# Low-part split of weights on GPSIMD in smaller pieces, MLA softmax scale folded into the query-norm gains, shorter MLA max and output steps on VectorE

A Trainium2 kernel in raw Bass, reviewed for correctness before it was run.

## The reference

~~~python
import jax, jax.numpy as jnp
from jax import lax
import numpy as np
D_MODEL = 2048
BATCH = 1
SEQ = 512
DEPTH = 2
MIX_WIDTH = D_MODEL
EPS = 1e-6
BLOCK = 128
NEG = -1e30
SWA_WIDTH = MIX_WIDTH // 2
SWA_HEAD_DIM = 64
SWA_Q_HEADS = SWA_WIDTH // SWA_HEAD_DIM
SWA_KV_HEADS = 2
SWA_GROUP = SWA_Q_HEADS // SWA_KV_HEADS
WINDOW = 128
MLA_WIDTH = MIX_WIDTH - SWA_WIDTH
MLA_V_DIM = 128
MLA_HEADS = MLA_WIDTH // MLA_V_DIM
MLA_NOPE_DIM = 128
MLA_ROPE_DIM = 64
MLA_QK_DIM = MLA_NOPE_DIM + MLA_ROPE_DIM
Q_LORA_RANK = 384
KV_LORA_RANK = 256
ROPE_THETA = 10000.0
A_Q = SWA_Q_HEADS * SWA_HEAD_DIM
A_KV = SWA_KV_HEADS * SWA_HEAD_DIM
A_GATE = SWA_WIDTH
B_GATE = MLA_WIDTH
IN_WIDTH = A_Q + 2 * A_KV + A_GATE + Q_LORA_RANK + KV_LORA_RANK + MLA_ROPE_DIM + B_GATE
SPLIT_POINTS = (
    A_Q,
    A_Q + A_KV,
    A_Q + 2 * A_KV,
    A_Q + 2 * A_KV + A_GATE,
    A_Q + 2 * A_KV + A_GATE + Q_LORA_RANK,
    A_Q + 2 * A_KV + A_GATE + Q_LORA_RANK + KV_LORA_RANK,
    A_Q + 2 * A_KV + A_GATE + Q_LORA_RANK + KV_LORA_RANK + MLA_ROPE_DIM,
)
def rmsnorm(x, g):
    xf = x.astype(jnp.float32)
    y = xf * lax.rsqrt(jnp.mean(xf * xf, axis=-1, keepdims=True) + EPS) * g.astype(jnp.float32)
    return y.astype(x.dtype)
def rope(x, cos, sin):
    half = x.shape[-1] // 2
    x1, x2 = x[..., :half], x[..., half:]
    cos = cos.astype(x.dtype)
    sin = sin.astype(x.dtype)
    return jnp.concatenate([x1 * cos - x2 * sin, x2 * cos + x1 * sin], axis=-1)
def swa_attention(q, k, v, sinks):
    b, s = q.shape[0], q.shape[1]
    nb = s // BLOCK
    qb = q.reshape(b, nb, BLOCK, SWA_KV_HEADS, SWA_GROUP, SWA_HEAD_DIM)
    pad = ((0, 0), (BLOCK, 0), (0, 0), (0, 0))
    kp = jnp.pad(k, pad).reshape(b, nb + 1, BLOCK, SWA_KV_HEADS, SWA_HEAD_DIM)
    vp = jnp.pad(v, pad).reshape(b, nb + 1, BLOCK, SWA_KV_HEADS, SWA_HEAD_DIM)
    kk = jnp.concatenate([kp[:, :-1], kp[:, 1:]], axis=2)
    vv = jnp.concatenate([vp[:, :-1], vp[:, 1:]], axis=2)
    scores = jnp.einsum('bnqhgd,bnkhd->bnhgqk', qb, kk).astype(jnp.float32) * (SWA_HEAD_DIM ** -0.5)
    qi = jnp.arange(BLOCK)[:, None]
    ki = jnp.arange(2 * BLOCK)[None, :]
    delta = BLOCK + qi - ki
    key_pos = (jnp.arange(nb)[:, None] - 1) * BLOCK + jnp.arange(2 * BLOCK)[None, :]
    valid = ((delta >= 0) & (delta < WINDOW))[None] & (key_pos >= 0)[:, None, :]
    slopes = jnp.exp2(-8.0 * jnp.arange(1, SWA_Q_HEADS + 1, dtype=jnp.float32) / SWA_Q_HEADS)
    slopes = slopes.reshape(SWA_KV_HEADS, SWA_GROUP)
    alibi = -slopes[:, :, None, None] * delta.astype(jnp.float32)[None, None]
    scores = jnp.where(valid[None, :, None, None], scores + alibi, NEG)
    sink = sinks.astype(jnp.float32).reshape(SWA_KV_HEADS, SWA_GROUP, 1, 1)
    sink = jnp.broadcast_to(sink, scores.shape[:-1] + (1,))
    probs = jax.nn.softmax(jnp.concatenate([scores, sink], axis=-1), axis=-1)[..., :-1]
    out = jnp.einsum('bnhgqk,bnkhd->bnqhgd', probs.astype(v.dtype), vv)
    return out.reshape(b, s, SWA_WIDTH)
def mla_attention(c_q, c_kv, k_rope, q_a_g, kv_a_g, w_q_b, w_kv_b, cos, sin):
    b, s = c_q.shape[0], c_q.shape[1]
    q = (rmsnorm(c_q, q_a_g) @ w_q_b).reshape(b, s, MLA_HEADS, MLA_QK_DIM)
    q_nope = q[..., :MLA_NOPE_DIM]
    q_rope = rope(q[..., MLA_NOPE_DIM:], cos[:, None, :], sin[:, None, :])
    kv = (rmsnorm(c_kv, kv_a_g) @ w_kv_b).reshape(b, s, MLA_HEADS, MLA_NOPE_DIM + MLA_V_DIM)
    k_nope = kv[..., :MLA_NOPE_DIM]
    v = kv[..., MLA_NOPE_DIM:]
    k_r = rope(k_rope, cos, sin)
    nb = s // BLOCK
    qn_b = q_nope.reshape(b, nb, BLOCK, MLA_HEADS, MLA_NOPE_DIM).transpose(1, 0, 2, 3, 4)
    qr_b = q_rope.reshape(b, nb, BLOCK, MLA_HEADS, MLA_ROPE_DIM).transpose(1, 0, 2, 3, 4)
    key_pos = jnp.arange(s)
    scale = MLA_QK_DIM ** -0.5
    def one_block(args):
        qn, qr, i = args
        sc = (jnp.einsum('bqhd,bkhd->bhqk', qn, k_nope)
              + jnp.einsum('bqhd,bkd->bhqk', qr, k_r)).astype(jnp.float32) * scale
        q_pos = i * BLOCK + jnp.arange(BLOCK)
        mask = key_pos[None, :] <= q_pos[:, None]
        p = jax.nn.softmax(jnp.where(mask, sc, NEG), axis=-1)
        return jnp.einsum('bhqk,bkhd->bqhd', p.astype(v.dtype), v)
    out = lax.map(one_block, (qn_b, qr_b, jnp.arange(nb)))
    return out.transpose(1, 0, 2, 3, 4).reshape(b, s, MLA_WIDTH)
def first_inputs(seed: int = 0) -> dict:
    key = jax.random.key(seed)
    ks = jax.random.split(key, 11)
    f32 = jnp.float32
    x = jax.random.normal(ks[0], (BATCH, SEQ, D_MODEL), f32)
    attn_norm_g = 1.0 + 0.02 * jax.random.normal(ks[1], (DEPTH, D_MODEL), f32)
    w_in = jax.random.normal(ks[2], (DEPTH, D_MODEL, IN_WIDTH), f32) * D_MODEL ** -0.5
    swa_sinks = 0.5 * jax.random.normal(ks[3], (DEPTH, SWA_Q_HEADS), f32)
    q_a_norm_g = 1.0 + 0.02 * jax.random.normal(ks[4], (DEPTH, Q_LORA_RANK), f32)
    kv_a_norm_g = 1.0 + 0.02 * jax.random.normal(ks[5], (DEPTH, KV_LORA_RANK), f32)
    w_q_b = jax.random.normal(ks[6], (DEPTH, Q_LORA_RANK, MLA_HEADS * MLA_QK_DIM), f32) * Q_LORA_RANK ** -0.5
    w_kv_b = jax.random.normal(ks[7], (DEPTH, KV_LORA_RANK, MLA_HEADS * (MLA_NOPE_DIM + MLA_V_DIM)), f32) * KV_LORA_RANK ** -0.5
    w_out = jax.random.normal(ks[8], (DEPTH, MIX_WIDTH, D_MODEL), f32) * MIX_WIDTH ** -0.5
    final_norm_g = 1.0 + 0.02 * jax.random.normal(ks[9], (D_MODEL,), f32)
    return {"x": x, "attn_norm_g": attn_norm_g, "w_in": w_in, "swa_sinks": swa_sinks,
            "q_a_norm_g": q_a_norm_g, "kv_a_norm_g": kv_a_norm_g, "w_q_b": w_q_b,
            "w_kv_b": w_kv_b, "w_out": w_out, "final_norm_g": final_norm_g}
def first_block(x, attn_norm_g, w_in, swa_sinks, q_a_norm_g, kv_a_norm_g, w_q_b, w_kv_b, w_out, final_norm_g):
    b, s = x.shape[0], x.shape[1]
    pos = jnp.arange(s, dtype=jnp.float32)
    inv_freq = ROPE_THETA ** (-jnp.arange(0, MLA_ROPE_DIM, 2, dtype=jnp.float32) / MLA_ROPE_DIM)
    ang = pos[:, None] * inv_freq[None, :]
    cos, sin = jnp.cos(ang), jnp.sin(ang)
    for l in range(DEPTH):
        h = rmsnorm(x, attn_norm_g[l])
        proj = h @ w_in[l]
        qa, ka, va, ga, cq, ckv, kr, gb = jnp.split(proj, SPLIT_POINTS, axis=-1)
        ya = swa_attention(qa.reshape(b, s, SWA_Q_HEADS, SWA_HEAD_DIM),
                           ka.reshape(b, s, SWA_KV_HEADS, SWA_HEAD_DIM),
                           va.reshape(b, s, SWA_KV_HEADS, SWA_HEAD_DIM),
                           swa_sinks[l]) * jax.nn.silu(ga)
        yb = mla_attention(cq, ckv, kr, q_a_norm_g[l], kv_a_norm_g[l], w_q_b[l], w_kv_b[l],
                           cos, sin) * jax.nn.silu(gb)
        x = x + jnp.concatenate([ya, yb], axis=-1) @ w_out[l]
    return rmsnorm(x, final_norm_g)
DEPTH_2 = 1
N_META = 16
SB_HEADS = 8
SB_HEAD_DIM = D_MODEL // 16
SB_WIDTH = SB_HEADS * SB_HEAD_DIM
POOL_WINDOWS = (2, 4, 8, 16)
POOL_GROUPS = len(POOL_WINDOWS)
POOL_WIDTH = D_MODEL // 2
POOL_GROUP_DIM = POOL_WIDTH // POOL_GROUPS
Q_BLOCK = 128
RMS_EPS = 1e-6
IN_SIZES = (SB_WIDTH, SB_WIDTH, SB_WIDTH, SB_WIDTH, POOL_WIDTH, POOL_WIDTH, D_MODEL, D_MODEL)
IN_COLS = sum(IN_SIZES)
def rmsnorm_2(x, gain):
    xf = x.astype(jnp.float32)
    y = xf * lax.rsqrt(jnp.mean(xf * xf, axis=-1, keepdims=True) + RMS_EPS)
    return (y * gain.astype(jnp.float32)).astype(x.dtype)
def stick_breaking_block(q_blk, k_pre, v_pre, q0):
    nq = q_blk.shape[1]
    nk = k_pre.shape[1]
    z = jnp.einsum('bqhd,bkhd->bhqk', q_blk.astype(jnp.float32), k_pre.astype(jnp.float32)) * (SB_HEAD_DIM ** -0.5)
    qpos = q0 + jnp.arange(nq)
    kpos = jnp.arange(nk)
    causal = kpos[None, :] < qpos[:, None]
    log_1m_beta = jnp.where(causal, jax.nn.log_sigmoid(-z), 0.0)
    between = lax.cumsum(log_1m_beta, axis=3, reverse=True) - log_1m_beta
    a = jnp.where(causal, jnp.exp(jax.nn.log_sigmoid(z) + between), 0.0)
    o = jnp.einsum('bhqk,bkhd->bqhd', a, v_pre.astype(jnp.float32))
    return o
def stick_breaking_attention(q, k, v):
    L = q.shape[1]
    bounds = [(0, N_META)] + [(s, min(s + Q_BLOCK, L)) for s in range(N_META, L, Q_BLOCK)]
    outs = [stick_breaking_block(q[:, s:e], k[:, :e], v[:, :e], s) for (s, e) in bounds]
    return jnp.concatenate(outs, axis=1)
def multiscale_pool(u):
    L = u.shape[1]
    wmax = max(POOL_WINDOWS)
    c = jnp.cumsum(jnp.pad(u, ((0, 0), (wmax, 0), (0, 0))), axis=1)
    steps = jnp.arange(1, L + 1, dtype=jnp.float32)[None, :, None]
    outs = []
    for g, w in enumerate(POOL_WINDOWS):
        sl = slice(g * POOL_GROUP_DIM, (g + 1) * POOL_GROUP_DIM)
        win_sum = c[:, wmax:, sl] - c[:, wmax - w:wmax - w + L, sl]
        cnt = jnp.minimum(steps, float(w))
        outs.append(win_sum / cnt - u[:, :, sl])
    return jnp.stack(outs, axis=2)
def hybrid_layer(x, gain, w_in, pool_w, pool_scale, w_attn_up, w_pool_up, w_out):
    B, L, _ = x.shape
    h = rmsnorm_2(x, gain)
    zin = h @ w_in.astype(h.dtype)
    cuts = np.cumsum(IN_SIZES)[:-1].tolist()
    q, k, v, g_attn, u, g_pool, m_attn, m_pool = jnp.split(zin, cuts, axis=-1)
    q = q.reshape(B, L, SB_HEADS, SB_HEAD_DIM)
    k = k.reshape(B, L, SB_HEADS, SB_HEAD_DIM)
    v = v.reshape(B, L, SB_HEADS, SB_HEAD_DIM)
    o_attn = stick_breaking_attention(q, k, v).reshape(B, L, SB_WIDTH)
    o_attn = (o_attn * jax.nn.silu(g_attn.astype(jnp.float32))).astype(x.dtype)
    y_attn = o_attn @ w_attn_up.astype(x.dtype)
    pooled = multiscale_pool(u.astype(jnp.float32))
    mixed = jnp.einsum('blgc,gcd->blgd', pooled, pool_w.astype(jnp.float32)).reshape(B, L, POOL_WIDTH)
    o_pool = (mixed * pool_scale.astype(jnp.float32) * jax.nn.silu(g_pool.astype(jnp.float32))).astype(x.dtype)
    y_pool = o_pool @ w_pool_up.astype(x.dtype)
    merged = jax.nn.sigmoid(m_attn) * y_attn + jax.nn.sigmoid(m_pool) * y_pool
    return x + merged @ w_out.astype(x.dtype)
def second_inputs(seed: int = 0) -> dict:
    key = jax.random.key(seed)
    ks = jax.random.split(key, 10)
    f32 = jnp.float32
    x = jax.random.normal(ks[0], (BATCH, SEQ, D_MODEL), f32)
    meta_tokens = jax.random.normal(ks[1], (N_META, D_MODEL), f32)
    norm_gain = 1.0 + 0.02 * jax.random.normal(ks[2], (DEPTH_2, D_MODEL), f32)
    w_in = jax.random.normal(ks[3], (DEPTH_2, D_MODEL, IN_COLS), f32) * D_MODEL ** -0.5
    pool_w = jax.random.normal(ks[4], (DEPTH_2, POOL_GROUPS, POOL_GROUP_DIM, POOL_GROUP_DIM), f32) * POOL_GROUP_DIM ** -0.5
    pool_scale = 1.0 + 0.1 * jax.random.normal(ks[5], (DEPTH_2, POOL_WIDTH), f32)
    w_attn_up = jax.random.normal(ks[6], (DEPTH_2, SB_WIDTH, D_MODEL), f32) * SB_WIDTH ** -0.5
    w_pool_up = jax.random.normal(ks[7], (DEPTH_2, POOL_WIDTH, D_MODEL), f32) * POOL_WIDTH ** -0.5
    w_out = jax.random.normal(ks[8], (DEPTH_2, D_MODEL, D_MODEL), f32) * D_MODEL ** -0.5
    final_gain = 1.0 + 0.02 * jax.random.normal(ks[9], (D_MODEL,), f32)
    return {"x": x, "meta_tokens": meta_tokens, "norm_gain": norm_gain, "w_in": w_in,
            "pool_w": pool_w, "pool_scale": pool_scale, "w_attn_up": w_attn_up,
            "w_pool_up": w_pool_up, "w_out": w_out, "final_gain": final_gain}
def second_block(x, meta_tokens, norm_gain, w_in, pool_w, pool_scale, w_attn_up, w_pool_up, w_out, final_gain):
    B = x.shape[0]
    meta = jnp.broadcast_to(meta_tokens.astype(x.dtype)[None], (B, N_META, x.shape[2]))
    hs = jnp.concatenate([meta, x], axis=1)
    for layer in range(DEPTH_2):
        hs = hybrid_layer(hs, norm_gain[layer], w_in[layer], pool_w[layer], pool_scale[layer],
                          w_attn_up[layer], w_pool_up[layer], w_out[layer])
    return rmsnorm_2(hs, final_gain)[:, N_META:]
def setup_inputs(seed=0):
    out = dict(first_inputs(seed))
    for name, value in second_inputs(seed + 1).items():
        if name != "x":
            out[name + "_2"] = value
    return out
def reference(
    x, attn_norm_g, w_in, swa_sinks, q_a_norm_g, kv_a_norm_g, w_q_b, w_kv_b, w_out,
    final_norm_g, meta_tokens_2, norm_gain_2, w_in_2, pool_w_2, pool_scale_2, w_attn_up_2,
    w_pool_up_2, w_out_2, final_gain_2,
):
    x = first_block(
        x, attn_norm_g, w_in, swa_sinks, q_a_norm_g, kv_a_norm_g, w_q_b, w_kv_b, w_out,
        final_norm_g,
    )
    return second_block(
        x, meta_tokens_2, norm_gain_2, w_in_2, pool_w_2, pool_scale_2, w_attn_up_2, w_pool_up_2,
        w_out_2, final_gain_2,
    )
_drawn_inputs = setup_inputs
def setup_inputs(seed=0):
    import zlib
    import numpy as np
    out = dict(_drawn_inputs(seed))
    spreads = {}
    factors = {'attn_norm_g': 6.916,
     'swa_sinks': 3.745,
     'q_a_norm_g': 8.0,
     'kv_a_norm_g': 8.0,
     'meta_tokens_2': 4.388,
     'norm_gain_2': 5.622,
     'final_gain_2': 2.845}
    for name, (base, spread) in spreads.items():
        noise = np.random.default_rng([zlib.crc32(name.encode()), seed]).standard_normal(out[name].shape)
        drawn = base * np.exp(spread * noise) if base else spread * noise
        out[name] = __import__('jax').numpy.asarray(drawn.astype(out[name].dtype))
    for name, factor in factors.items():
        out[name] = (out[name] * factor).astype(out[name].dtype)
    return out
~~~

## The kernel before

This version passed the check below.

Parts that the change does not touch are left out, as marked.

~~~python
from contextlib import ExitStack
import concourse.bass as bass
from concourse import mybir
import numpy as np
P = 128
D = 2048
T = 512
KT = D // P
NB = T // P
META = 16
TM = T + META
SWA_GROUPS = 4
MLA_HEADS = 8
ROPE = 64
SB_HEADS = 8
POOL_WINDOWS = (2, 4, 8, 16)
EPS = 1e-6
RAW = 2
RING = 3
LO_BY_DVE = 8
ROPE_GAP = 2
MASKED = -1e30
SWA_SCALE = 64.0 ** -0.5
MLA_SCALE = 192.0 ** -0.5
SB_SCALE = 128.0 ** -0.5
C_KA, C_GA, C_CQ, C_CKV, C_KR, C_GB = 1024, 1280, 2304, 2688, 2944, 3008
C2_U, C2_GP, C2_MA, C2_MP = 4096, 5120, 6144, 8192
ALU = mybir.AluOpType
ACT = mybir.ActivationFunctionType
F32 = mybir.dt.float32
F32R = mybir.dt.float32r
AX_X = mybir.AxisListType.X
SCORE_AT = {"swa": (0, 128, 384, 640), "mla": (0, 128, 384, 768), "sb": (0, 144, 416, 816)}
PT_AT = {"swa": (0, 256, 512, 768), "mla": (0, 512, 896, 1152), "sb": (0, 512, 896, 1152)}
PT_COLS = {"swa": 896, "mla": 1280, "sb": 1280}
SB_COLS = 1344
MLA_ORDER = ((3,), (2,), (1, 0))
EARLY_READS = {"mla0": range(5), "mlav": (3, 4), "mla1": range(2), "swa": (0,), "sb": (0, 1, 2)}
def plan_groups():
    groups = []
    def group(kind, l, i, ktiles, outs, **more):
        groups.append({**dict(kind=kind, l=l, i=i, chunks=[ktiles[a:a + 2] for a in range(0, len(ktiles), 2)],
                              outs=outs, banks=(0, 1, 2, 3)), **more})
    full = list(range(KT))
    for l in range(2):
# ... lines 46 to 52 left out
        for h in range(0, MLA_HEADS, 2):
            if h == 0:
                group("mlav", l, 0, [], ["v both, half the tokens", "v, other half"], banks=(None, None, None, 0, 1))
            else:
                group("mla0", l, h // 2, [], ["qr both", "qn", "kn", "v both, half the tokens", "v, other half"],
# ... lines 58 to 71 left out
def plan_steps():
# ... lines 73 to 79 left out
    def later(gap, *step):
        rank = {"values": 1, "hi": 2, "output": 2, "read": 3, "mla_norm": 4, "gate_log": 5, "x_rest": 6}.get(step[0], 0)
        waiting.append((slot[0] + gap, rank, number[0], step))
        number[0] += 1
# ... lines 84 to 233 left out
def hybrid_program(nc, a, out):
# ... lines 235 to 272 left out
    x_scr = [nc.dram_tensor(f"x_scr{l}", (D, T), F32, kind="Internal").ap() for l in range(2)]
    latent_scr = nc.dram_tensor("latent_scr", (2, P, 13 * T), F32, kind="Internal").ap()
    merged_scr = nc.dram_tensor("merged_scr", (KT, P, 2 * T), F32, kind="Internal").ap()
    with ExitStack() as ctx:
        def sb(name, shape, dt=F32):
            return ctx.enter_context(nc.sbuf_tensor(name, shape, dt))
        def sem(name):
            return ctx.enter_context(nc.semaphore(name))
# ... lines 281 to 315 left out
        bank = [ctx.enter_context(nc.psum_tensor(f"bank{i}", [P, T], F32)) for i in range(4)]
        work = [ctx.enter_context(nc.psum_tensor(f"work{i}", [P, T], F32)) for i in range(3)]
        o_bank = ctx.enter_context(nc.psum_tensor("o_bank", [P, T], F32))
        bank += work
        G_ATTN = (0, 16)
        G_NORM2, G_FINAL1, G_FINAL2, G_BOTH = 32, 48, 64, 80
        G_LATENT = ((96, 99), (101, 104))
        G_POOL = 106
# ... lines 324 to 356 left out
        meta = gate[:, 0, 2 * P:2 * P + KT * META].rearrange("p (k t) -> p k t", k=KT)
        def gate_views(gi, part):
            kind = groups[gi]["kind"]
            if kind == "sb":
# ... lines 361 to 428 left out
        block = ctx.enter_context(nc.Block())
        def score_bank(kind, i):
            if kind == "sb":
                return (work[1][:, 0:144], work[1][:, 144:416], work[2][:, 0:400], work[1][:, :])[i]
# ... lines 433 to 437 left out
        LATENTS = 13 * T
# ... lines 439 to 444 left out
        N_CONST = len(const_loads)
# ... lines 446 to 520 left out
        def _(sp):
# ... lines 522 to 529 left out
            def load_chunk(c):
                if c >= RAW:
                    sp.wait_ge(lo_ready, c - RAW + 1)
                nk = n_k(c)
                for at, src in pieces(c):
# ... lines 535 to 538 left out
            for step in steps:
# ... lines 540 to 547 left out
                elif step[0] == "x_fetch":
                    g = groups[step[1]]
                    l, i = g["l"], g["i"]
                    if i == 0 and l < 2:
                        sp.wait_ge(y_done, y_count["mla", l, MLA_HEADS - 1])
                    elif i == 0:
                        sp.wait_ge(tile_ready, tile("up", 2, 7, 3) + 1)
# ... lines 555 to 574 left out
        def _(act):
# ... lines 576 to 583 left out
            def root_of(dst, src):
                asked()
                act.activation(dst, src, ACT.Sqrt).then_inc(from_act, 1)
                nc.scalar.preload_act_table_set("natural_log_exp_and_others")
            def gates(gi, part, second):
                views = gate_views(gi, part)
                asked_gates[0] += 1
# ... lines 591 to 628 left out
            def new_x_hi(l, m, k):
# ... lines 630 to 640 left out
                if l == 1:
                    act.wait_ge(x_sq, sq_count(k) + 1)
                    act.activation(sq[:, :], src, ACT.Square,
                                   scale=gains[:, G_FINAL1 + m:G_FINAL1 + m + 1]).then_inc(x_squared, 1)
                if l < 2:
                    act.dma_start(x_scr[l][m * P:(m + 1) * P, :], buf[:, m % 4, :]).then_inc(x_saved[m % 4], 16)
            act.dma_start(gains[:, :], a["gains"]).then_inc(gains_in, 16)
            nc.scalar.preload_act_table_set("natural_log_exp_and_others")
            xk = [KT]
            for step in steps:
# ... lines 651 to 665 left out
                elif name in ("finish", "norm_latent"):
                    root_of(stat[:, 7, :], stat[:, 6, :])
                elif name == "sum_x":
                    root_of(stat[:, 7, :], stat[:, 6, :])
                    if step[1] == 2:
                        root_of(stat[:, 7, :], stat[:, 5, :])
                elif name == "spread_latent" and step[2] == 1:
                    l = step[1]
# ... lines 674 to 683 left out
                elif name == "x_rest":
                    g = groups[step[1]]
                    new_x_hi(g["l"], 4 * g["i"] + step[2], xk[0])
                    xk[0] += 1
                elif name == "hi":
                    gi, m = step[1:]
                    g = groups[gi]
# ... lines 691 to 698 left out
                            ins = act.activation(probs2[p0:p0 + 32, T:2 * T], src[q0:q0 + 32, :], ACT.Copy)
                    else:
                        ins = act.activation(mla_dst(g, m)[:, 0], src[:, :], ACT.Copy)
                    ins.then_inc(mla_hi, 1)
                elif name in ("gate_log", "gate_min"):
                    gates(step[1], step[2], name == "gate_min")
                elif name == "swa_scores":
                    h = heads[step[1]]
                    asked()
                    for i in range(NB):
                        at = SCORE_AT["swa"][i]
                        w = P if i == 0 else 2 * P
                        act.activation(probs[:, at:at + w], probs[:, at:at + w], ACT.Exp,
                                       bias=stat[:, 1, i:i + 1], scale=SWA_SCALE,
                                       accum_out=stat[:, 2, i:i + 1])
                    head_no = h["h"] + 8 * h["e"]
                    act.activation(stat[:, 3, :], stat[:, 1, :], ACT.Exp,
                                   bias=sinks[:, h["l"], head_no:head_no + 1]).then_inc(from_act, 1)
                elif name == "mla_scores":
                    for blocks in MLA_ORDER:
                        asked()
                        for i in blocks:
                            at, w = SCORE_AT["mla"][i], P * (i + 1)
                            ins = act.activation(probs[:, at:at + w], score_bank("mla", i), ACT.Exp,
                                                 bias=stat[:, 1, i:i + 1], scale=MLA_SCALE,
                                                 accum_out=stat[:, 2, i:i + 1])
                        ins.then_inc(from_act, 1)
                elif name == "sb_scores2":
                    asked()
                    link(act.activation(probs2[:, :], probs[:, :], ACT.Abs))
                    link(act.activation(probs2[:, :], probs2[:, :], ACT.Exp, scale=-1.0))
                    act.activation(probs2[:, :], probs2[:, :], ACT.Ln, bias=1.0).then_inc(from_act, 1)
                elif name == "sb_exp":
                    asked()
                    act.activation(probs[:, :], probs[:, :], ACT.Exp).then_inc(probs_ready, 1)
                elif name in ("transpose", "transpose2"):
                    h = heads[step[1]]
                    kind = h["kind"]
                    if h["j"] >= 1:
                        act.wait_ge(pv_done, h["j"])
                    for b in turn_banks(kind, name):
                        lo, hi_ = T * b, min(T * b + T, PT_COLS[kind])
                        act.wait_ge(turned, h["turn0"] + b + 1)
                        act.activation(pt[:, 0, lo:hi_], turn_bank(kind, b)[:, 0:hi_ - lo], ACT.Copy).then_inc(pt_hi, 1)
                    if name == "transpose2":
                        act.wait_ge(turned, h["turn0"] + 4)
                        act.activation(ptm_sb[32:32 + META, :], o_bank[0:META, :], ACT.Copy)
                        act.activation(ptm_sb[0:META, :], o_bank[0:META, :], ACT.Copy).then_inc(pt_hi, 1)
        @block.gpsimd
        def _(pool):
            def weight_lo(c):
                pool.wait_ge(hi_ready, c + 1)
                nk, w = n_k(c), width(c)
                raw = w_raw[:, c % RAW, 0:nk, 0:w]
                hi = w_hi[:, c % RING, 0:nk, 0:w].bitcast(F32)
                lo = w_lo[:, c % RING, 0:nk, 0:w]
                if chunks[c][1] == "swa":
                    raw = raw.rearrange("p k (x a j c) -> p (k x) a j c", x=2, a=2, j=2)
                    hi = hi.rearrange("p k (x j a c) -> p (k x) a j c", x=2, a=2, j=2)
                    lo = lo.rearrange("p k (x j a c) -> p (k x) a j c", x=2, a=2, j=2)
                    nc.gpsimd.tensor_tensor(lo[:, :, 0], raw[:, :, 0], hi[:, :, 0], ALU.subtract)
                    raw, hi, lo = raw[:, :, 1], hi[:, :, 1], lo[:, :, 1]
                nc.gpsimd.tensor_tensor(lo, raw, hi, ALU.subtract).then_inc(lo_ready, 1)
            pool.wait_ge(lo_ready, LO_BY_DVE)
            outputs = 0
            for step in steps:
                name = step[0]
                if name == "load" and step[1] >= LO_BY_DVE:
                    weight_lo(step[1])
                elif name == "hi" and groups[step[1]]["kind"] == "mla0" and step[2] == 0:
                    g = groups[step[1]]
                    swapped = probs2[:, T:2 * T]
                    pool.wait_ge(mla_hi, swaps_before(step[1]) + 1)
                    nc.gpsimd.tensor_tensor(swapped, swapped, sin[:, :], ALU.mult).then_inc(sin_done, 1)
                elif name == "output":
                    h = heads[step[1]]
                    y = mixed[:, 8 + h["h"]]
                    outputs += 1
                    pool.wait_ge(y_hi, outputs)
                    nc.gpsimd.tensor_tensor(y[:, 1], tmp[:, 0, :], y[:, 0].bitcast(F32), ALU.subtract
                                            ).then_inc(y_done, 1)
        @block.tensor
        def _(pe):
            sums, metas, folds = [0], [0], [0]
            def three(dst, lhs, rhs, start, stop, skip=False):
                pe.matmul(dst, lhs[0], rhs[0], start=start, stop=False, skip_group_check=skip)
                pe.matmul(dst, lhs[0], rhs[1], start=False, stop=False, skip_group_check=skip)
                return pe.matmul(dst, lhs[1], rhs[0], start=False, stop=stop, skip_group_check=skip)
            def partition_sum(src, n):
                pe.wait_ge(sum_in, sums[0] + 1)
                if sums[0] > 0:
                    pe.wait_ge(sum_read, sums[0])
                pe.matmul(work[1][:, 0:n], ones[:, :], src, start=True, stop=True).then_inc(sum_out, 1)
                sums[0] += 1
            def token_sums(dst, src, first=True, last=True):
                for b in range(NB):
                    ins = pe.matmul(dst[:, 2 * b:2 * b + 2], src[:, b * P:(b + 1) * P], ones[:, 0:2],
                                    start=first and b == 0, stop=last, skip_group_check=True)
                return ins
            def sums_wanted():
# ... lines 799 to 801 left out
            def wait_operands(gi, m, kt):
# ... lines 803 to 812 left out
                if kind == "wo" and l < 2 and i == 0:
                    pe.wait_ge(y_done, y_count["swa", l, kt] if kt < 8 else y_count["mla", l, kt - 8])
                if kind == "up" and i == 0 and kt == 0:
                    pe.wait_ge(y_done, ys)
# ... lines 817 to 822 left out
            def very_first_product():
                pe.wait_ge(hi_ready, 1)
                for kt in range(2):
                    pe.wait_ge(x_hi, kt + 1)
                    pe.matmul(bank[0][:, :], w_hi[:, 0, kt, 0:P], act_in[:, kt, 0, :], start=kt == 0, stop=False)
                pe.wait_ge(lo_ready, 1)
                for kt in range(2):
                    pe.matmul(bank[0][:, :], w_lo[:, 0, kt, 0:P], act_in[:, kt, 0, :], start=False, stop=False)
# ... lines 831 to 834 left out
            def product(gi, c, m, first, last):
# ... lines 836 to 845 left out
                if first and kind == "mla0" and i == 0:
                    pe.wait_ge(pt_lo, heads[first_mla[l]]["turn0"])
                pe.wait_ge(lo_ready, c + 1)
                hi, lo = w_hi[:, c % RING], w_lo[:, c % RING]
                for kk, kt in enumerate(kts):
# ... lines 851 to 899 left out
            for step in steps:
# ... lines 901 to 1039 left out
                elif name == "values":
                    h = heads[step[1]]
                    kind, l = h["kind"], h["l"]
                    pe.wait_ge(pt_lo, h["turn0"] + {"swa": 2, "mla": 3, "sb": 4}[kind])
                    if h["y0"] and h["e"] == 0:
                        pe.wait_ge(y_done, h["y0"])
# ... lines 1046 to 1065 left out
                elif name == "pool_mix":
                    c, t = step[1:]
                    pe.wait_ge(lo_ready, c + 1)
                    pe.wait_ge(pool_ready, t + 1)
                    if t:
# ... lines 1071 to 1079 left out
                elif name == "finish":
# ... lines 1081 to 1087 left out
                    pe.wait_ge(roots_ready, 1)
                    pe.matmul(work[2][:, :], ones[:, :], r_x[:, :], start=True, stop=True).then_inc(roots_spread, 1)
        @block.vector
        def _(v):
            seq, got, sums, metas, vts, gates, his = [0], [0], [0], [0], [0], [0], [0]
            def link(ins):
                ins.then_inc(v_seq, 1)
                seq[0] += 1
                v.wait_ge(v_seq, seq[0])
            def ask(ins):
                ins.then_inc(to_act, 1)
            def answer():
# ... lines 1100 to 1151 left out
            def evac_x(gi, g):
# ... lines 1153 to 1162 left out
                for mm in range(4):
                    m, kx = 4 * i + mm, KT * l + 4 * i + mm
                    if l < 2 and kx >= 4:
                        v.wait_ge(x_saved[m % 4], 16 * (kx // 4))
                    full(gi, mm)
                    new = buf[:, mm, :] if l < 2 else x_plain[:, m, :]
                    v.tensor_tensor(new, bank[mm][:, :], x_slot(m), ALU.add).then_inc(x_new, 1)
                    v.wait_ge(x_new, kx + 1)
                    signal(bank_free)
                    signal(x_read)
# ... lines 1173 to 1283 left out
            def read_mla(gi, m):
# ... lines 1285 to 1291 left out
                else:
                    v.wait_ge(mla_hi, his[0])
                    v.tensor_tensor(dst[:, 1], src[:, :], dst[:, 0].bitcast(F32), ALU.subtract).then_inc(bank_free, 1)
                    v.wait_ge(bank_free, tile_no[gi, m] + 1)
                signal(tile_ready)
# ... lines 1297 to 1326 left out
            def query_split(gi, m):
                q, src = mixed[:, 2 * groups[gi]["i"] + m], tmp[:, m, :]
                for e in range(2):
                    ins = v.tensor_copy(q[head_rows(e), e, :], src[head_rows(e), :])
                link(ins)
                for e in range(2):
                    own, other = head_rows(e), head_rows(1 - e)
                    ins = v.tensor_tensor(q[other, e, :], src[own, :], q[own, e, :].bitcast(F32), ALU.subtract)
                link(ins)
            def read_meta(gi):
# ... lines 1337 to 1342 left out
            def pool_group(gi):
                t = groups[gi]["i"]
                v.wait_ge(folded, metas[0])
                v.tensor_copy(probs[:, 0:META], o_bank[:, 0:META])
                v.tensor_copy(probs2[:, 0:META], o_bank[:, META:2 * META]).then_inc(fold_read, 1)
                v.wait_ge(fold_read, metas[0])
                for m in range(2):
# ... lines 1350 to 1352 left out
                    while w < POOL_WINDOWS[t]:
                        lo = 2 * w - 1
                        link(v.tensor_tensor(window[1 - cur][:, lo:TM], window[cur][:, lo:TM],
                                             window[cur][:, lo - w:TM - w], ALU.add))
                        w, cur = 2 * w, 1 - cur
                    less = window[1 - cur][:, META:TM]
                    link(v.scalar_tensor_tensor(less, window[cur][:, META:TM], 1.0 / w, u[:, META:TM],
                                                ALU.mult, ALU.subtract))
                    link(split(pooled[:, m], less))
                signal(pool_ready)
            v.wait_ge(gains_in, 16)
            v.tensor_tensor(gains[:, G_BOTH:G_BOTH + KT], gains[:, G_FINAL1:G_FINAL1 + KT],
                            gains[:, G_NORM2:G_NORM2 + KT], ALU.mult).then_inc(const_ready, 1)
            for step in steps:
                name = step[0]
                if name == "x_in":
                    m = step[1]
                    lo_of_x(-1, m, x_plain[:, m, :], m).then_inc(x_read, 1)
                elif name == "x_square":
                    m = step[1]
                    add_square(m == 0, acc[:, :], m)
                elif name == "load" and step[1] < LO_BY_DVE:
                    c = step[1]
                    v.wait_ge(hi_ready, c + 1)
                    v.tensor_tensor(w_lo[:, c % RING], w_raw[:, c % RAW], w_hi[:, c % RING].bitcast(F32), ALU.subtract
                                    ).then_inc(lo_ready, 1)
                elif name == "constants":
                    v.wait_ge(const_in, 16 * N_CONST)
                    link(v.tensor_scalar(sinks8[:, :, :], sinks[:, :, :], 1.0 / SWA_SCALE, None, ALU.mult))
                elif name == "sum_meta":
                    work_m = tmp[:, 0, 0:KT * META].rearrange("p (k t) -> p k t", k=KT)
                    link(v.tensor_tensor(work_m, meta, meta, ALU.mult))
                    v.tensor_reduce(meta_acc[:, 0:META], work_m.rearrange("p k t -> p t k"), AX_X, ALU.add
                                    ).then_inc(sum_in, 1)
                    read_sum(r_meta[:, :], meta_root, work[1][:, 0:META], D)
                    link(v.tensor_tensor(work_m, meta, gains[:, G_NORM2:G_NORM2 + KT].unsqueeze(2)
                                         .to_broadcast([P, KT, META]), ALU.mult))
                    link(v.tensor_copy(meta_in[:, :, 0, :], work_m))
                    link(v.tensor_tensor(fold[:, :], ident[0:2 * META, 0:META], ident[0:2 * META, META:2 * META],
                                         ALU.add))
                    link(v.tensor_tensor(fold[:, :], fold[:, :], r_meta[0:2 * META, :], ALU.mult))
                    link(v.tensor_tensor(meta_in[:, :, 1, :], work_m, meta_in[:, :, 0, :].bitcast(F32), ALU.subtract))
                elif name == "read":
                    read(*step[1:])
                elif name == "rotate":
                    rotate_queries(step[1])
                elif name == "q_split":
                    query_split(step[1], 1)
                    for m in range(3):
                        signal(tile_ready)
                    signal(gate_in)
                elif name == "gate_min":
                    gate_answer()
                    for x, b in gate_views(*step[1:]):
                        ins = v.scalar_tensor_tensor(b, x, 0.0, b, ALU.min, ALU.subtract)
                    ins.then_inc(gate_in, 1)
                elif name == "gate_mul":
                    gate_answer()
                    g = groups[step[1]]
                    for n, (x, b) in enumerate(gate_views(*step[1:])):
                        if g["kind"] == "pool":
                            for m in range(2):
                                col = G_POOL + 2 * g["i"] + m
                                link(v.scalar_tensor_tensor(x[:, m, :], x[:, m, :], gains[:, col:col + 1],
                                                            b[:, m, :], ALU.mult, ALU.mult))
                        elif g["kind"] == "gb":
                            w = 1 if g["i"] == 1 else 2
                            at = 8 + 4 * g["i"] + 2 * n + step[2]
                            link(v.tensor_tensor(gate_plain[:, at - 8:at - 8 + w, 0, :], x, b, ALU.mult))
                            if g["i"] == 1 and step[2] < 3:
                                signal(gate_in)
# ... lines 1424 to 1427 left out
                elif name == "sum_x":
                    signal(sum_in)
                    root, last = stat[:, 6, :], step[1] == 2
                    if last:
                        v.wait_ge(sum_out, sums[0] + 1)
                        link(v.tensor_scalar(stat[:, 5, :], by_token(work[2]), 1.0 / D, None, ALU.mult))
                    read_sum(root, stat[:, 7, :], by_token(work[1]), D)
                    on_diagonal((acc2 if last else r_x)[:, :], root).then_inc(sum_in, 1)
                    if last:
                        scale2 = stat[:, 5, :]
                        link(v.tensor_tensor(scale2, scale2, root, ALU.mult))
                        link(v.tensor_tensor(scale2, scale2, root, ALU.mult))
                        link(v.tensor_scalar(scale2, scale2, EPS, None, ALU.add))
                        link(inverse_root(scale2, stat[:, 7, :]))
                        link(v.tensor_tensor(scale2, scale2, root, ALU.mult))
                        on_diagonal(r_x[:, :], scale2).then_inc(sum_in, 1)
# ... lines 1444 to 1449 left out
                elif name == "norm_latent":
                    l, which = step[1:]
                    read_sum(stat[:, 6, :], stat[:, 7, :], by_token(work[1]), (384, 256)[which])
                    on_diagonal(sq[:, :], stat[:, 6, :]).then_inc(sum_in, 1)
                elif name == "spread_latent":
                    l, which = step[1:]
# ... lines 1456 to 1470 left out
                elif name == "swa_values":
# ... lines 1472 to 1480 left out
                    for e in range(2):
                        own = head_rows(e)
                        v.tensor_tensor(k_swa[own, e, 1, :], k[own, :], k_swa[own, e, 0, :].bitcast(F32),
                                        ALU.subtract)
                    vts[0] += 1
                    v.wait_ge(v_turned, vts[0])
# ... lines 1487 to 1489 left out
                    for e in range(2):
                        link(v.tensor_copy(dst[:, 0, :, 2 * e, :], src[:, :, e, :]))
                        link(v.tensor_tensor(dst[:, 1, :, 2 * e, :], src[:, :, e, :],
                                             dst[:, 0, :, 2 * e, :].bitcast(F32), ALU.subtract))
                    signal(v_ready)
                elif name == "meta_kv":
                    v.wait_ge(folded, metas[0])
                    link(split(k_sb[:, :, 0:META], o_bank[:, 0:META]))
                    if metas[0] == 1:
                        link(v.memset(y_flat[:, 3104:3744].bitcast(F32), 0.0))
                    v.tensor_copy(vm_sb[64:64 + META, :], o_bank[0:META, P:2 * P])
                    link(v.tensor_copy(vm_sb[0:META, :], o_bank[0:META, P:2 * P]))
                    v.tensor_tensor(vm_sb[32:32 + META, :], o_bank[0:META, P:2 * P], vm_sb[0:META, :].bitcast(F32),
                                    ALU.subtract).then_inc(fold_read, 1)
                    v.wait_ge(fold_read, metas[0])
                    signal(meta_kv_ready)
# ... lines 1506 to 1510 left out
                elif name == "swa_scores":
# ... lines 1512 to 1518 left out
                    v.wait_ge(scored, h["score0"] + 2)
                    link(v.scalar_tensor_tensor(
                        probs[:, 384:896].rearrange("p (b k) -> p b k", b=2),
                        delta[:, 128:384].unsqueeze(1).to_broadcast([P, 2, 256]), factor,
                        work[1][:, :].rearrange("p (b k) -> p b k", b=2), ALU.mult, ALU.add))
                    later3 = probs[:, 128:896].rearrange("p (b k) -> p b k", b=3)
                    v.tensor_reduce(stat[:, 0, 0:1], probs[:, 0:128], AX_X, ALU.max)
                    link(v.tensor_reduce(stat[:, 0, 1:4], later3, AX_X, ALU.max))
                    ask(v.tensor_scalar(stat[:, 1, :], stat[:, 0, :], sinks8[:, l, no:no + 1], -SWA_SCALE,
                                        ALU.max, ALU.mult))
                elif name == "swa_norm":
                    answer()
                    later3 = probs[:, 128:896].rearrange("p (b k) -> p b k", b=3)
                    link(v.tensor_tensor(stat[:, 4, :], stat[:, 2, :], stat[:, 3, :], ALU.add))
                    link(v.reciprocal(stat[:, 5, :], stat[:, 4, :]))
                    link(v.tensor_scalar(probs[:, 0:128], probs[:, 0:128], stat[:, 5, 0:1], None, ALU.mult))
                    link(v.tensor_tensor(later3, later3, stat[:, 5, 1:4].unsqueeze(2).to_broadcast([P, 3, 256]),
                                         ALU.mult))
                    signal(probs_ready)
                elif name == "mla_scores":
                    h = heads[step[1]]
                    for n, blocks in enumerate(MLA_ORDER):
                        v.wait_ge(scored, h["score0"] + n + 1)
                        for i in blocks:
                            ins = v.tensor_reduce(stat[:, 0, i:i + 1], score_bank("mla", i), AX_X, ALU.max)
                        link(ins)
                        cols = slice(blocks[-1], blocks[0] + 1)
                        ask(v.tensor_scalar(stat[:, 1, cols], stat[:, 0, cols], -MLA_SCALE, None, ALU.mult))
                elif name == "mla_norm":
                    for blocks in MLA_ORDER:
                        answer()
                        cols = slice(blocks[-1], blocks[0] + 1)
                        link(v.reciprocal(stat[:, 5, cols], stat[:, 2, cols]))
                        for i in blocks:
                            at, w = SCORE_AT["mla"][i], P * (i + 1)
                            ins = v.tensor_scalar(probs[:, at:at + w], probs[:, at:at + w], stat[:, 5, i:i + 1], None,
                                                  ALU.mult)
                    ins.then_inc(probs_ready, 1)
                elif name in ("sb_scores", "sb_scores2"):
                    h = heads[step[1]]
                    for i in (range(3) if name == "sb_scores" else (3,)):
                        v.wait_ge(scored, h["score0"] + max(1, i))
                        at = SCORE_AT["sb"][i]
                        end = at + META + P * (i + 1)
                        if i == 3:
                            at += META
                        link(v.tensor_scalar(probs[:, at:end], score_bank("sb", i), SB_SCALE, None, ALU.mult))
                        if i == 1:
                            signal(scores_read)
                    if name == "sb_scores":
                        at = SCORE_AT["sb"][3]
                        v.tensor_scalar(probs[:, at:at + META], work[2][:, 400:400 + META], SB_SCALE, None, ALU.mult)
                    if name == "sb_scores2":
                        signal(to_act)
                elif name == "sb_scan":
                    answer()
                    link(v.scalar_tensor_tensor(probs2[:, :], probs[:, :], 0.0, probs2[:, :], ALU.max, ALU.add))
                    for i in range(NB):
                        at, w = SCORE_AT["sb"][i], META + P * (i + 1)
                        back = probs2[:, at:at + w][:, ::-1]
                        link(v.tensor_tensor_scan(back, back, back, 0.0, ALU.add, ALU.bypass))
                    ask(v.tensor_tensor(probs[:, :], probs[:, :], probs2[:, :], ALU.subtract))
                elif name in ("transpose", "transpose2"):
                    h = heads[step[1]]
                    kind = h["kind"]
                    for b in turn_banks(kind, name):
                        lo, hi_ = T * b, min(T * b + T, PT_COLS[kind])
                        v.wait_ge(pt_hi, h["turn0"] + b + 1)
                        v.tensor_tensor(pt[:, 1, lo:hi_], turn_bank(kind, b)[:, 0:hi_ - lo],
                                        pt[:, 0, lo:hi_].bitcast(F32), ALU.subtract).then_inc(pt_lo, 1)
                    if name == "transpose2":
                        v.wait_ge(pt_hi, h["turn0"] + 4)
                        v.tensor_tensor(ptm_sb[64:64 + META, :], o_bank[0:META, :], ptm_sb[0:META, :].bitcast(F32),
                                        ALU.subtract).then_inc(pt_lo, 1)
                elif name == "output" or (name == "values" and heads[step[1]]["kind"] != "mla"):
                    h = heads[step[1]]
                    kind, t = h["kind"], h["h"]
                    if kind == "swa" and h["e"] == 0:
                        continue
                    v.wait_ge(pv_done, h["j"] + 1)
                    y = mixed[:, 8 + t if kind == "mla" else t]
                    if kind == "mla":
                        link(v.tensor_tensor(tmp[:, 0, :], o_bank[:, :], gate_plain[:, t, 0, :], ALU.mult))
                        v.tensor_copy(y[:, 0], tmp[:, 0, :]).then_inc(y_hi, 1)
                        continue
                    link(v.tensor_tensor(tmp[:, 0, :], o_bank[:, :], gate[:, t % 2 if kind == "swa" else 0, :],
                                         ALU.mult))
                    link(split(y, tmp[:, 0, :]))
                    signal(y_done)
                elif name == "pool":
                    pool_group(step[1])
                elif name == "pool_mix":
                    c, t = step[1:]
                    for m in range(2):
                        v.wait_ge(mm_done, chunk_done[c] - 1 + m)
                        link(v.tensor_tensor(tmp[:, m, :], work[1 + m][:, :], gate[:, m, :], ALU.mult))
                        link(split(mixed[:, 8 + 2 * t + m], tmp[:, m, :]))
                    signal(pool_done)
                elif name == "finish":
                    read_sum(stat[:, 6, :], stat[:, 7, :], by_token(work[1]), D)
                    on_diagonal(r_x[:, :], stat[:, 6, :]).then_inc(roots_ready, 1)
                    v.wait_ge(roots_spread, 1)
                    for m in range(KT):
                        v.scalar_tensor_tensor(x_plain[:, m, :], x_plain[:, m, :], gains[:, G_FINAL2 + m:G_FINAL2 + m + 1],
                                               work[2][:, :], ALU.mult, ALU.mult).then_inc(out_ready, 1)
def kernel(**inputs):
    import numpy as _np
    import concourse.bacc as _bacc
# ... lines 1627 to 1636 left out
    final = _np.asarray(inputs["final_norm_g"])
    arrays["gains"] = _np.ascontiguousarray(_np.concatenate(
        [columns(inputs["attn_norm_g"][0]), columns(inputs["attn_norm_g"][1]), columns(inputs["norm_gain_2"][0]),
         columns(final), columns(inputs["final_gain_2"]), columns(final),
# ... lines 1641 to 1644 left out
    arrays["ones"] = _np.ones((P, P), f32)
    q, k = _np.arange(P)[:, None], _np.arange(P)[None, :]
    big = f32(3e31)
    diag = _np.where(k <= q, q - k, big).astype(f32)
# ... lines 1649 to 1652 left out
    freq = (f32(10000.0) ** (-_np.arange(0, ROPE, 2, dtype=f32) / f32(ROPE))).astype(f32)
    ang = (freq[:, None] * _np.arange(T, dtype=f32)[None, :]).astype(f32)
    arrays["cos"] = _np.concatenate([_np.cos(ang)] * 4, axis=0).astype(f32)
    arrays["sin"] = _np.concatenate([-_np.sin(ang), _np.sin(ang)] * 2, axis=0).astype(f32)
    nc = _bacc.Bacc("TRN2", target_bir_lowering=False, num_devices=1)
    a = {n: nc.dram_tensor(f"in_{n}", v.shape, _mybir.dt.from_np(v.dtype), kind="ExternalInput").ap()
         for n, v in arrays.items()}
    out = nc.dram_tensor("outT", (D, T), _mybir.dt.float32, kind="ExternalOutput").ap()
# ... lines 1661 to 1664 left out
~~~

## The change

The change shortens dependent VectorE chains around MLA attention. The 192^-0.5 scale moves into the query-latent norm gains once at start-up, so the row maximum can be taken and negated in a single reduction and the exponential needs no scale. The gated MLA output is computed twice from PSUM, once rounded into the operand slot and once plain into `tmp`, instead of being computed, waited for and copied. GPSIMD computes the low part of each weight chunk that it handles in pieces of at most 256 columns or their equivalent, so that no single instruction holds the SBUF port it shares with VectorE for long.

~~~diff
--- before.py
+++ after.py
@@ -17,8 +17,9 @@
 EPS = 1e-6
 RAW = 2
 RING = 3
 LO_BY_DVE = 8
+LO_COLS = 256
 ROPE_GAP = 2
 MASKED = -1e30
 SWA_SCALE = 64.0 ** -0.5
 MLA_SCALE = 192.0 ** -0.5
@@ -719,9 +720,9 @@
                         asked()
                         for i in blocks:
                             at, w = SCORE_AT["mla"][i], P * (i + 1)
                             ins = act.activation(probs[:, at:at + w], score_bank("mla", i), ACT.Exp,
-                                                 bias=stat[:, 1, i:i + 1], scale=MLA_SCALE,
+                                                 bias=stat[:, 1, i:i + 1],
                                                  accum_out=stat[:, 2, i:i + 1])
                         ins.then_inc(from_act, 1)
                 elif name == "sb_scores2":
                     asked()
@@ -755,11 +756,15 @@
                 if chunks[c][1] == "swa":
                     raw = raw.rearrange("p k (x a j c) -> p (k x) a j c", x=2, a=2, j=2)
                     hi = hi.rearrange("p k (x j a c) -> p (k x) a j c", x=2, a=2, j=2)
                     lo = lo.rearrange("p k (x j a c) -> p (k x) a j c", x=2, a=2, j=2)
-                    nc.gpsimd.tensor_tensor(lo[:, :, 0], raw[:, :, 0], hi[:, :, 0], ALU.subtract)
-                    raw, hi, lo = raw[:, :, 1], hi[:, :, 1], lo[:, :, 1]
-                nc.gpsimd.tensor_tensor(lo, raw, hi, ALU.subtract).then_inc(lo_ready, 1)
+                    parts = [(slice(None), slice(2 * kx, 2 * kx + 2), a) for a in range(2) for kx in range(2)]
+                else:
+                    parts = [(slice(None), k, slice(at, min(at + LO_COLS, w)))
+                             for k in range(nk) for at in range(0, w, LO_COLS)]
+                for part in parts:
+                    ins = nc.gpsimd.tensor_tensor(lo[part], raw[part], hi[part], ALU.subtract)
+                ins.then_inc(lo_ready, 1)
             pool.wait_ge(lo_ready, LO_BY_DVE)
             outputs = 0
             for step in steps:
                 name = step[0]
@@ -1378,8 +1383,12 @@
                                     ).then_inc(lo_ready, 1)
                 elif name == "constants":
                     v.wait_ge(const_in, 16 * N_CONST)
                     link(v.tensor_scalar(sinks8[:, :, :], sinks[:, :, :], 1.0 / SWA_SCALE, None, ALU.mult))
+                    for q_gain, _ in G_LATENT:
+                        cols = gains[:, q_gain:q_gain + 3]
+                        ins = v.tensor_scalar(cols, cols, MLA_SCALE, None, ALU.mult)
+                    link(ins)
                 elif name == "sum_meta":
                     work_m = tmp[:, 0, 0:KT * META].rearrange("p (k t) -> p k t", k=KT)
                     link(v.tensor_tensor(work_m, meta, meta, ALU.mult))
                     v.tensor_reduce(meta_acc[:, 0:META], work_m.rearrange("p k t -> p t k"), AX_X, ALU.add
@@ -1539,12 +1548,10 @@
                     h = heads[step[1]]
                     for n, blocks in enumerate(MLA_ORDER):
                         v.wait_ge(scored, h["score0"] + n + 1)
                         for i in blocks:
-                            ins = v.tensor_reduce(stat[:, 0, i:i + 1], score_bank("mla", i), AX_X, ALU.max)
-                        link(ins)
-                        cols = slice(blocks[-1], blocks[0] + 1)
-                        ask(v.tensor_scalar(stat[:, 1, cols], stat[:, 0, cols], -MLA_SCALE, None, ALU.mult))
+                            ins = v.tensor_reduce(stat[:, 1, i:i + 1], score_bank("mla", i), AX_X, ALU.max, negate=True)
+                        ask(ins)
                 elif name == "mla_norm":
                     for blocks in MLA_ORDER:
                         answer()
                         cols = slice(blocks[-1], blocks[0] + 1)
@@ -1597,10 +1604,10 @@
                         continue
                     v.wait_ge(pv_done, h["j"] + 1)
                     y = mixed[:, 8 + t if kind == "mla" else t]
                     if kind == "mla":
-                        link(v.tensor_tensor(tmp[:, 0, :], o_bank[:, :], gate_plain[:, t, 0, :], ALU.mult))
-                        v.tensor_copy(y[:, 0], tmp[:, 0, :]).then_inc(y_hi, 1)
+                        v.tensor_tensor(y[:, 0], o_bank[:, :], gate_plain[:, t, 0, :], ALU.mult)
+                        v.tensor_tensor(tmp[:, 0, :], o_bank[:, :], gate_plain[:, t, 0, :], ALU.mult).then_inc(y_hi, 1)
                         continue
                     link(v.tensor_tensor(tmp[:, 0, :], o_bank[:, :], gate[:, t % 2 if kind == "swa" else 0, :],
                                          ALU.mult))
                     link(split(y, tmp[:, 0, :]))
~~~

## The check

The check is the build for the chip, then a run in the instruction-level simulator with its race detector on. The run must end, and the outputs must be finite and agree with the reference within bounds. The ways it can end:

A. it passes
B. a data race: two accesses to the same memory (SBUF, PSUM or DRAM) that nothing orders, a PSUM bank conflict among them
C. a semaphore race: a wait that different increments can meet, or an increment or clear that is not ordered with a wait and can change what the wait sees
D. deadlock or hang: instructions wait on each other for ever, whether the build finds the cycle, the simulator stops, or the run times out
E. NaN or inf turns up in an output or on the way
F. wrong values: finite, but they differ from the reference by more than the check allows
G. a read of memory that was never written or still holds another tile's data, or an access out of bounds
H. the build refuses the kernel: no space, an operand or instruction that the hardware rules do not allow, or a check of the builder such as low-precision accumulation
I. the chip stops the program with an error

## The review, before the run

**Scale folding: safe.**
- `G_LATENT = ((96, 99), (101, 104))`, so the loop scales columns 96–98 and 101–103. That is 3 × 128 = 384 query gains per layer; the kv gains at 99 and 104 are untouched.
- Both the nope and rope parts of q come linearly from that latent, so every score gets the factor once.
- The write follows `v.wait_ge(gains_in, 16)` and ends in `link(ins)`. It precedes the latent norms, whose `on_diagonal` step should need the constants awaited there.
- Concurrent ACT reads of `gains` use other columns.
- The additive mask is no longer scaled, but at about -1e30 it still gives exp = 0.

**Negated maximum: safe.**
- `stat[:, 1, i]` takes minus the max directly, and `stat[:, 0]` has no other MLA reader.
- There is still one `ask` per entry of `MLA_ORDER`, so three against ACT's three `asked()`.
- For `(1, 0)` the increment sits on the second reduction. Completion is in order, as `mla_norm` already assumes with `ins.then_inc(probs_ready, 1)`.
- The previous head's ACT reads of `stat[:, 1]` ended before its `answer()` calls.
- `negate=True` has no earlier use in the code shown, which leaves a small build or semantics risk.

**GPSIMD pieces: safe.**
- For swa, `(k x)` is 4 with two k-tiles per chunk. Two `kx` slices times two `a` values cover everything.
- Elsewhere `min(at + LO_COLS, w)` covers the tail.
- One `lo_ready` increment per chunk remains, on the last piece. The old swa branch already used one increment for two instructions.

**MLA output: least trusted.**
The old code computed `tmp` from `o_bank` and the gate, linked, then copied `tmp` to `y[:, 0]`. The new code writes `y[:, 0]` first, then reads `gate_plain[:, t, 0, :]` again for `tmp`, with no `link` between. This is correct only if `gate_plain` and `y` are different memory.

The definition of `gate_plain` is not shown, but its use points to the same bytes:
- `y = mixed[:, 8 + t]`, with planes 0 (high) and 1 (low).
- The gate store computes `at = 8 + 4 * g["i"] + 2 * n + step[2]` and then uses `gate_plain[:, at - 8:..., 0, :]`. That is `mixed` slot numbering, shifted to a view starting at slot 8.
- The otherwise odd index 0 is the high plane of a high/low pair. "Plain" suggests an F32 view of an F32R buffer.
- Space agrees. `mixed` with 16 × 2 × 512 fp32 is 64 KiB per partition, and `act_in` another 64 KiB. With weight rings, probabilities, transposes and tables, a separate 16 KiB for gates hardly fits in about 208 KiB.
- Slots 8–15 could hold gates until the MLA outputs land, as slots 0–7 hold swa queries before their outputs.

If they alias, the first product overwrites the gate of head `t`. The second then reads bytes the preceding VectorE instruction has just written. The Trainium skill's VectorE page says the pipeline drain does not make a same-engine read-after-write safe. This kernel uses `link` for such dependencies throughout, so the race detector should report it. Were it tolerated, `tmp` would be o·(o·g) instead of o·g when the write had landed. GPSIMD would then form a wrong low part, `tmp - y[:, 0]`, for every MLA head.

The rest of this step holds:
- `y_hi` on the second instruction covers both writes.
- GPSIMD's earlier read of `tmp` is ordered through `y_done`, PE's `pe.wait_ge(y_done, h["y0"])`, and `pv_done`.
- `o_bank` is reused only after `y_done`, so the second PSUM read is protected.
- `y_hi` and `y_done` counts are unchanged, so no new deadlock appears.

Chances: A 30%, B 47%, C 1%, D 1%, E 2%, F 15%, G 1%, H 3%, I 0%.
Forecast: B

## The result

The version failed with a data race.

~~~text
RaceCondition: Single-core race (core 0)
READ(gate_plain_50) without proper synchronization with prior op WRITE(mixed) which is DVE instruction #456, but this READ is only synchronized with DVE instructions through #452.
Prior Instruction I-23946 : DVE TensorTensor wait:S[pv_done]>=17 out=[dt.float32r@mixed_set+8192:[[16384, 128], [1, 512]]] in=[dt.float32@o_bank_set:[[512, 128], [1, 512]], dt.float32@gate_plain_50_set:[[8192, 128], [1, 512]]] op=AluOpType.mult 
Current Instruction I-23947 : DVE TensorTensor out=[dt.float32@buf_set:[[2048, 128], [1, 512]]] in=[dt.float32@o_bank_set:[[512, 128], [1, 512]], dt.float32@gate_plain_50_set:[[8192, 128], [1, 512]]] op=AluOpType.mult  update:S[y_hi]++1
~~~

## The repair

A later version passed the same check. Against the failing version:

~~~diff
--- before.py
+++ after.py
@@ -1599,20 +1599,20 @@
                                         ALU.subtract).then_inc(pt_lo, 1)
                 elif name == "output" or (name == "values" and heads[step[1]]["kind"] != "mla"):
                     h = heads[step[1]]
                     kind, t = h["kind"], h["h"]
                     if kind == "swa" and h["e"] == 0:
                         continue
                     v.wait_ge(pv_done, h["j"] + 1)
                     y = mixed[:, 8 + t if kind == "mla" else t]
                     if kind == "mla":
-                        v.tensor_tensor(y[:, 0], o_bank[:, :], gate_plain[:, t, 0, :], ALU.mult)
-                        v.tensor_tensor(tmp[:, 0, :], o_bank[:, :], gate_plain[:, t, 0, :], ALU.mult).then_inc(y_hi, 1)
+                        v.tensor_tensor(tmp[:, 0, :], o_bank[:, :], gate_plain[:, t, 0, :], ALU.mult)
+                        v.tensor_tensor(y[:, 0], o_bank[:, :], gate_plain[:, t, 0, :], ALU.mult).then_inc(y_hi, 1)
                         continue
                     link(v.tensor_tensor(tmp[:, 0, :], o_bank[:, :], gate[:, t % 2 if kind == "swa" else 0, :],
                                          ALU.mult))
                     link(split(y, tmp[:, 0, :]))
                     signal(y_done)
                 elif name == "pool":
                     pool_group(step[1])
                 elif name == "pool_mix":
                     c, t = step[1:]
~~~

## Why

The fault is in the MLA branch of the VectorE output step. The two lines are:

`v.tensor_tensor(y[:, 0], o_bank[:, :], gate_plain[:, t, 0, :], ALU.mult)`
`v.tensor_tensor(tmp[:, 0, :], o_bank[:, :], gate_plain[:, t, 0, :], ALU.mult).then_inc(y_hi, 1)`

`y` is `mixed[:, 8 + t]`. The message shows that `gate_plain` lies over the upper half of `mixed`. One partition of `mixed` holds 16384 elements, which is 16 slots × 2 planes × 512. One partition of `gate_plain` holds 8192, which is 8 × 2 × 512.

The write is at `mixed_set+8192`. That is slot 8, plane 0, because 8 × 1024 = 8192. The read is at `gate_plain_50_set` with no offset, so t = 0. The detector names a WRITE(mixed) as the unsynchronized prior op of a READ(gate_plain_50), so the two handles share bytes, which fits element 0 of one being element 8192 of the other. The gate store agrees: it computes `at = 8 + ...` and then indexes `gate_plain[:, at - 8:...]`.

The wait `S[pv_done]>=17` is `h["j"] + 1` with j = 16, and t = 0 makes it an MLA head numbered 0. I-23946 overwrites that head's gate with the rounded product. I-23947 then reads the same 512 columns as its gate operand. There is no `link` between them, and the second instruction carries no wait. The detector therefore finds the reader synchronized only through DVE instruction #452, while the write is #456.

The old version was sound. It read the gate once, into `tmp`, waited through `link`, and only then wrote `y[:, 0]` from `tmp`. The new version needs the gate twice but destroys it after the first use.

The repair exchanges the two lines. The `tmp` product now only reads the gate. The `y[:, 0]` product reads the gate and overwrites it in place, with input and output on exactly the same columns. Nothing in this step reads that gate afterwards. What remains between the two is a write after a read on one in-order engine, and the later run accepted it. `y_hi` again sits on the second instruction, so GPSIMD starts its subtraction after both.

This cures the fault; it does not merely silence the check. `tmp` holds o·g, `y[:, 0]` holds its rounded form, and the low part is their difference. Both lines of the repair belong to the cure, and the diff contains nothing else.

Adding a `link` between the lines in their failing order (not run) would probably have satisfied the detector for this pair and left the values wrong. The second product would then always use the overwritten gate. `tmp` would become o times the rounded o·g, and the high and low parts together would come to about o²·g.

The other parts of the change stay as they were in the version that passed, so none of them breaks the check. These are the scaled query gains, the reduction with `negate=True`, the exponential without `scale`, and the GPSIMD pieces of `LO_COLS`.

The evidence does not settle how far the outputs would have drifted, since the run stopped at the race. The line that allocates `gate_plain` is among those left out. Its place follows from the message and the indexing.

## On a chip

It would most likely do harm: every column in which the second product sees the overwritten gate gives a wrong `tmp`, and so a wrong low part for that MLA head, with no error raised. The code gives the dependency, and the Trainium skill's VectorE page (VectorE: DVE Perf Modes) says that the pipeline flush between VectorE instructions does not order a read after a write. Where the next instruction copied the tail of a just-written tile, it measured about the last 32 bf16 columns as stale, so most of the 512 columns here would probably read the overwritten gate.

## The review in hindsight

The review named both the cause and the letter. The deciding step was reading the gate store's arithmetic: `at = 8 + 4 * g["i"] + 2 * n + step[2]` followed by `gate_plain[:, at - 8:..., 0, :]` is `mixed` slot numbering shifted by eight, and the plane index 0 matches `y[:, 0]`. From there it followed the order in which the two products are issued and found no `link` between them. The message confirms the aliasing with `mixed_set+8192` against `gate_plain_50_set`.

It also worked out that, once the write had landed, `tmp` would be o·(o·g). That shows a bare wait would not be a repair, although the review did not draw this conclusion.

The space argument was weaker support, because `act_in` and the other buffers could only be estimated. It was one pointer among several. The points closed as safe, among them the scaled gains, the negated maximum, the GPSIMD pieces and the reach of `y_hi`, all stand unchanged in the version that passed.

## What to carry to other kernels

When one result is computed twice from its sources in place of compute, wait and copy, check whether the first destination shares memory with a source that the second computation reads again. Differently named tensors can be the same bytes, and indexing such as adding a slot base and subtracting it again can give that away. If it does, the pure read has to come before the overwriting instruction; then check that the overwriting instruction's input and output coincide element for element with each other and with what the pure read takes, and that all other reads of those bytes, on the same engine or on others, are ordered before it. A wait between the two in the wrong order makes the wrong value certain.
